# A change to a kernel

A Trainium2 kernel in raw Bass. Each change is traced through the code before it is run; then its result is given, and at the end why.

## The inputs

From the reference program:

~~~python
D_MODEL = 1024
BATCH = 1
SEQ = 512
DEPTH = 1
HEAD_DIM = 64
SB_HEADS = 8
SA_HEADS = 8
SA_KV_HEADS = 2
IDX_HEADS = 8
IDX_DIM = 32
TOPK_MAX = 256
Q_BLOCK = 128
D_FF = 4 * D_MODEL
EPS = 1e-6
SB_W = SB_HEADS * HEAD_DIM
SA_QW = SA_HEADS * HEAD_DIM
SA_KVW = SA_KV_HEADS * HEAD_DIM
IDX_QW = IDX_HEADS * IDX_DIM
SPLIT_SIZES = (SB_W, SB_W, SB_W, SA_QW, SA_KVW, SA_KVW, IDX_QW, IDX_DIM, IDX_HEADS, D_MODEL, D_MODEL)
PROJ_W = SB_W * 3 + SA_QW + 2 * SA_KVW + IDX_QW + IDX_DIM + IDX_HEADS + 2 * D_MODEL
kernel_name = "hybrid_stickbreak_dsa_gated_block"
_drawn_inputs = setup_inputs
def setup_inputs(seed: int = 0) -> dict:
    key = jax.random.key(seed)
    ks = jax.random.split(key, 16)
    L = DEPTH
    def nrm(k, shape, fan_in):
        return jax.random.normal(k, shape, jnp.float32) * (fan_in ** -0.5)
    def gain(k, shape):
        return 1.0 + 0.02 * jax.random.normal(k, shape, jnp.float32)
    return {
        "x": jax.random.normal(ks[0], (BATCH, SEQ, D_MODEL), jnp.float32),
        "norm_mix": gain(ks[1], (L, D_MODEL)),
        "w_in": nrm(ks[2], (L, D_MODEL, PROJ_W), D_MODEL),
        "q_norm_sb": gain(ks[3], (L, HEAD_DIM)),
        "k_norm_sb": gain(ks[4], (L, HEAD_DIM)),
        "q_norm_sa": gain(ks[5], (L, HEAD_DIM)),
        "k_norm_sa": gain(ks[6], (L, HEAD_DIM)),
        "w_branch_sb": nrm(ks[7], (L, SB_W, D_MODEL), SB_W),
        "w_branch_sa": nrm(ks[8], (L, SA_QW, D_MODEL), SA_QW),
        "w_out": nrm(ks[9], (L, D_MODEL, D_MODEL), D_MODEL),
        "norm_mlp": gain(ks[10], (L, D_MODEL)),
        "w_ff1": nrm(ks[11], (L, D_MODEL, D_FF), D_MODEL),
        "w_ff2": nrm(ks[12], (L, D_FF, D_MODEL), D_FF),
    }
def setup_inputs(seed=0):
    import zlib
    import numpy as np
    out = dict(_drawn_inputs(seed))
    spreads = {}
    factors = {'q_norm_sb': 8.0, 'k_norm_sb': 8.0, 'q_norm_sa': 8.0, 'k_norm_sa': 8.0, 'norm_mlp': 3.367}
    for name, (base, spread) in spreads.items():
        noise = np.random.default_rng([zlib.crc32(name.encode()), seed]).standard_normal(out[name].shape)
        drawn = base * np.exp(spread * noise) if base else spread * noise
        out[name] = __import__('jax').numpy.asarray(drawn.astype(out[name].dtype))
    for name, factor in factors.items():
        out[name] = (out[name] * factor).astype(out[name].dtype)
    return out
~~~

## The kernel

This version passes the check below. Parts that the changes do not touch are left out, as marked.

~~~python
from contextlib import ExitStack
import concourse.bass as bass
from concourse import mybir
ALU = mybir.AluOpType
ACT = mybir.ActivationFunctionType
AX = mybir.AxisListType
F32 = mybir.dt.float32
F32R = mybir.dt.float32r
I32 = mybir.dt.int32
BF16 = mybir.dt.bfloat16
P = 128
S = 512
D = 1024
FF = 4 * D
TB = S // P
KD = D // P
HD = 64
SBH = 8
SAH, SAKV = 8, 2
GQ = SAH // SAKV
IXH, IXD = 8, 32
TOPK = min(256, S // 4)
EPS = 1e-6
MASKED = -1e30
TAKEN = -3e38
C_QSB, C_KSB, C_VSB, C_QSA, C_KVI = 0, 512, 1024, 1536, 2048
C_KW = 2560
C_GATE = 2600
RAW, CUT, SLAB = 4, 2, 2048
GROUPS = [C_KVI, C_QSB, C_KSB, C_QSA, C_VSB]
KVI, QSB, KSB, QSA, VSB = range(5)
SL_PROJ = 0
SL_GATE = SL_PROJ + 2 * len(GROUPS)
SL_BR = SL_GATE + 8
SL_OUT = SL_BR + 4
SL_FF = SL_OUT + 4
FG = 8
A11, S2, A12, S1, S4, S3, A22 = range(7)
HI = [A11, A12, S1, S2, S3, S4, A22]
LAST_BANK = [0, 1, 4, 5, 6, 7, 2, 3, 0]
OUT_PARTS = [(u % TB, 512 * (u // TB), 512 * (u // TB) + 512) for u in range(7)] + [(3, 512, 768), (3, 768, 1024)]
ZCOL = [0, 512, 1024, 896]
ZW = 1280
WARM = (4, 3)
def block_kernel(nc, x, norm_mix, w_in, q_norm_sb, k_norm_sb, q_norm_sa, k_norm_sa,
                 w_branch_sb, w_branch_sa, w_out, norm_mlp, w_ff1, w_ff2, out):
    ctx = ExitStack()
    with ctx:
        def sb(name, shape, dt, where=ctx):
            return where.enter_context(nc.sbuf_tensor(name, shape, dt))
        def sem(name):
            return ctx.enter_context(nc.semaphore(name))
        early = ExitStack()
        kv_sb = sb("kv_sb", [P, 2, 4, S], F32, early)
        kT_sb, v_sb = kv_sb[:, 0], kv_sb[:, 1]
        k_sa = sb("k_sa", [P, S], F32, early)
        v_sa = sb("v_sa", [P, TB, P], F32, early)
        lg = sb("lg", [P, 2, ZW], F32, early)
# ... lines 59 to 88 left out
        oT_sb = qo_sb[:, 0::2, :]
        qT_sa = sb("qT_sa", [P, 4, S], F32)
        ident = sb("ident", [P, P], F32)
        const_f = sb("const_f", [P, 3, P], F32)
# ... lines 93 to 114 left out
        def slot(j, n=1):
            return gates[:, j:j + n, :].rearrange("p a b -> p (a b)")
        x_tok = gates[:, 0:8, :].rearrange("p (m a) b -> p m (a b)", m=TB)
        xres = x_tok
        SQ = 8
# ... lines 120 to 128 left out
        b11, b12, b21, b22 = (r.rearrange("p (j n c) -> p n j c", j=2, n=2)[:, n] for r in raw_w for n in (0, 1))
        def pair(t):
            return t.rearrange("p (j c) -> p j c", j=2)
        t1, t2 = (pair(qT_sa[:, 2 * j:2 * j + 2, :].rearrange("p a b -> p (a b)")) for j in (0, 1))
        t3, t4 = pair(slot(10, 2)), t2
        right = {A11: b11, S2: t2, A12: b21, S1: t1, S4: b22, S3: t3, A22: t4}
        zsum = [slot(8), slot(9)]
        home3 = [(pair(cut3_hi[:, a:a + 1024]), pair(cut3_lo[:, a:a + 1024])) for a in (0, 1024)] + [
            (pair(home_hi[:, :]), pair(home_lo[:, :]))]
        home4 = [(pair(cut_hi[:, s, a:a + 1024]), pair(cut_lo[:, s, a:a + 1024])) for s in range(2) for a in (0, 1024)]
        home = [home3[j] for j in (1, 2, 0, 1, 2, 0, 2)]
        last_right = [b11, b21, b12, b22]
# ... lines 141 to 156 left out
        MOFF = [0, 128, 384, 768]
        topmask = [topm[:, MOFF[b]:MOFF[b] + (b + 1) * P] for b in range(TB)]
        weights = [gates[:, a:a + 3, :].rearrange("p a b -> p (a b)")[:, 0:ZW] for a in (8, 11)]
        sa_s = [lg_flat[:, j * S:(j + 1) * S] for j in range(4)]
        sa_bias = [qo_sb[:, 2 * j + 1, :] for j in range(4)]
        pT = [kv_sb[:, j].rearrange("p a b -> p (a b)").rearrange("p (g i r t) -> p g i r t", g=SAKV, i=4, r=2)
              for j in range(2)]
        ps = ctx.enter_context(nc.psum_tensor("ps", [P, 8 * S], F32))
        def bank(j, a=0, b=S):
            return ps[:, j * S + a:j * S + b]
# ... lines 167 to 222 left out
        tri_done = sem("tri_done")
# ... lines 224 to 231 left out
        bias_done = sem("bias_done")
        s_done = sem("s_done")
        smax_done = sem("smax_done")
        p_done = sem("p_done")
        pn_done = sem("pn_done")
# ... lines 237 to 270 left out
        def rows(w, r0, nk, c0, nc_):
            return w[r0:r0 + nk * P, c0:c0 + nc_].rearrange("(k p) c -> p k c", p=P)
        x_d = x[0]
        win, wsb, wsa, wout, wf1, wf2 = w_in[0], w_branch_sb[0], w_branch_sa[0], w_out[0], w_ff1[0], w_ff2[0]
        def slab_source(i):
            if i < SL_GATE:
                g, half = divmod(i - SL_PROJ, 2)
                return [(0, P, 4, rows(win, half * 512, 4, GROUPS[g], 512))]
            if i < SL_BR:
                return [(0, P, 8, rows(win, 0, 8, C_GATE + 256 * (i - SL_GATE), 256))]
            if i < SL_OUT:
# ... lines 282 to 285 left out
                return [(64 * g, 64, 4, wsa[256 * g:256 * g + 256, c0:c0 + 512].rearrange("(r d) c -> d r c", d=HD))
                        for g in range(SAKV)]
            n, half = divmod(i - SL_OUT, 2)
            return [(0, P, 4, rows(wout, half * 512, 4, n * 512, 512))]
        def slab_arrived(i):
            n = sum(len(slab_source(j)) for j in range(i % RAW, i + 1, RAW))
            return raw_in[i % RAW], 16 * n
        def slab_used(i):
            if i < SL_GATE:
                g, half = divmod(i - SL_PROJ, 2)
                return (proj_done, 4 * g + 4) if half or g == 0 else (half_done, g)
            if i < SL_BR:
                return gate_done, 2 * (i - SL_GATE) + 2
            if i < SL_OUT:
                return br_done, 4 * (i - SL_BR) + 4
            n, half = divmod(i - SL_OUT, 2)
            return (wo_done, 4 * n + 4) if half or n == 1 else (half_done, len(GROUPS))
        def ff_arrived(j, g):
            return raw_in[(SL_FF + j) % RAW], 16 * g + slab_arrived(SL_FF - RAW + j)[1] + 16
        def ff_slab(n, half):
            if isinstance(n, int) and n == 0 and half == 0:
                return cut3_hi[:, :], cut3_lo[:, :]
            return cut_hi[:, half, :], cut_lo[:, half, :]
        def prod_end(g, q):
            return 14 * g + 2 * q + 2
        def cut_slot(i, part, k, nk):
            w = SLAB // nk
            return part[:, i % CUT, k * w:(k + 1) * w]
        def act_cut(i, part=0, parts=1):
            if part == 0:
                nc.scalar.wait_ge(*slab_arrived(i))
                if i >= CUT:
                    nc.scalar.wait_ge(*slab_used(i - CUT))
            w = SLAB // parts
            cut = nc.scalar.activation(cut_slot(i, cut_hi, part, parts), raw[:, i % RAW, part * w:(part + 1) * w], ACT.Copy)
            if part == parts - 1:
                cut.then_inc(hi_done, 1)
        def dve_cut(i, part=0, parts=1):
            nc.vector.wait_ge(hi_done, i + 1)
            w = SLAB // parts
            cut = nc.vector.tensor_tensor(cut_slot(i, cut_lo, part, parts), raw[:, i % RAW, part * w:(part + 1) * w],
                                          cut_slot(i, cut_hi, part, parts).bitcast(F32), ALU.subtract)
            if part == parts - 1:
                cut.then_inc(lo_done, 1)
        def stationary_weights(i, k, nk, col, dst, rhs_hi, rhs_lo, start, stop):
            w_hi = cut_slot(i, cut_hi, k, nk)[:, col:col + P]
            w_lo = cut_slot(i, cut_lo, k, nk)[:, col:col + P]
            nc.tensor.matmul(dst, w_hi, rhs_hi, start=start, stop=False)
            nc.tensor.matmul(dst, w_hi, rhs_lo, start=False, stop=False)
            return nc.tensor.matmul(dst, w_lo, rhs_hi, start=False, stop=stop)
        def moving_weights(i, k, dst, l_hi, l_lo, start, stop):
            w_hi, w_lo = cut_slot(i, cut_hi, k, 4), cut_slot(i, cut_lo, k, 4)
            nc.tensor.matmul(dst, l_hi, w_hi, start=start, stop=False)
            nc.tensor.matmul(dst, l_hi, w_lo, start=False, stop=False)
            return nc.tensor.matmul(dst, l_lo, w_hi, start=False, stop=stop)
        def proj_bank(g, m):
            return (0, 1, 6, 7)[m] if g == VSB else m
        def gate_bank(f):
            return 6 if f == 0 or f >= 8 and f % 2 else 7
        def sa_head(n):
            r, g = divmod(n % 8, SAKV)
            return GQ * g + r
        block = ctx.enter_context(nc.Block())
        @block.sync
        def _(sp):
            def load(i):
                if i >= RAW:
                    sp.wait_ge(lo_done, i - RAW + 1)
                if i == RAW + 1:
                    sp.wait_ge(half_cut, 2)
                for p0, np_, nk, src in slab_source(i):
                    dst = raw[p0:p0 + np_, i % RAW, :].rearrange("p (k c) -> p k c", k=nk)
                    sp.dma_start(dst, src).then_inc(raw_in[i % RAW], 16)
            sp.dma_start(x_tok[:, 0, :], x_d[0:P, :]).then_inc(x_in[0], 16)
            def load_half(i, hf):
                dst = raw[:, i, :].rearrange("p (k c) -> p k c", k=4)
                sp.dma_start(dst[:, 2 * hf:2 * hf + 2, :], rows(win, 512 * i + 256 * hf, 2, GROUPS[KVI], 512)
                             ).then_inc(raw_in[i] if hf else half_in[i], 16)
            load_half(0, 0)
            sp.dma_start(x_tok[:, 1, :], x_d[P:2 * P, :]).then_inc(x_in[1], 16)
            load_half(0, 1)
            load_half(1, 0)
            load_half(1, 1)
            for m in range(2, TB):
                sp.dma_start(x_tok[:, m, :], x_d[m * P:(m + 1) * P, :]).then_inc(x_in[m], 16)
            for j, g in enumerate((q_norm_sb, k_norm_sb, q_norm_sa, k_norm_sa)):
                sp.dma_start(gain_rows[j:j + 1, :].rearrange("o (a b) -> o a b", b=HD),
                             g.unsqueeze(1).to_broadcast([1, 2, HD])).then_inc(gains_in, 16)
            sp.dma_start(kw_raw, rows(win, 0, 8, C_KW, 40)).then_inc(kw_in, 16)
            for i in range(2, 6):
                load(i)
            sp.wait_ge(kix_out, 1)
            for quad in range(4):
                p = slice(IXD * quad, IXD * quad + IXD)
                sp.dma_start(k_in[p, :], k_parts[quad % 2][0:IXD, :].bitcast(F32)).then_inc(ix_stacked, 16)
            sp.wait_ge(tr_out, 4)
            for quad in range(4):
                p = slice(IXD * quad, IXD * quad + IXD)
                for h in range(4):
                    sp.dma_start(q_in[p, h::4, :],
# ... lines 386 to 393 left out
            def load_f(n, half):
                j = (SL_FF + half) % RAW
                sp.dma_start(raw[:, j, :].rearrange("p (k c) -> p k c", k=8),
                             wf1[:, bass.ds(512 * n + 256 * half, 256)].rearrange("(k p) c -> p k c", p=P)
                             ).then_inc(raw_in[j], 16)
            def load_w(n, half):
                j = (SL_FF + 2 + half) % RAW
                sp.dma_start(raw[:, j, :].rearrange("p (j c) -> p j c", j=2),
                             wf2[bass.ds(512 * n, 512), :].rearrange("(j h p) c -> h p j c", h=2, p=P)[half]
                             ).then_inc(raw_in[j], 16)
# ... lines 404 to 413 left out
            def load_round(g, f0=True, rest=True):
                if f0:
                    sp.wait_ge(f_lo, 2 * g + 3)
                    load_f(g + 2, 0)
                if rest:
                    sp.wait_ge(r_lo, 7 * g + 1)
                    load_w(g + 1, 0)
                    if f0:
                        sp.wait_ge(f_lo, 2 * g + 4)
                        load_f(g + 2, 1)
                    sp.wait_ge(r_lo, 7 * g + 5)
                    load_w(g + 1, 1)
# ... lines 426 to 434 left out
        def _(pool):
            count = [0]
            def link(ins):
                count[0] += 1
                ins.then_inc(pool_self, 1)
                pool.wait_ge(pool_self, count[0])
            pool.memset(minus_half[:, :], -0.5)
            pool.memset(one_row, 1.0).then_inc(one_row_made, 1)
# ... lines 443 to 452 left out
            def rows_rsqrt(m):
                pool.wait_ge(row_sq, m + 1)
                link(pool.tensor_scalar(row_ms[:, m:m + 1], row_ss[:, m:m + 1], 1.0 / D, EPS, ALU.mult, ALU.add))
                pool.tensor_tensor(row_r[:, m:m + 1], row_ms[:, m:m + 1], minus_half[:, 0:1],
                                   ALU.pow).then_inc(row_ready, 1)
# ... lines 458 to 488 left out
            for n in range(32):
                b, w = n // 8, (n // 8 + 1) * P
                bias = sa_bias[n % 4][:, 0:w]
                if n == 4:
                    for i in range(SL_GATE + 2, SL_GATE + 5):
# ... lines 494 to 497 left out
                if n >= 4:
                    pool.wait_ge(smax_done, n - 3)
                if n % 8 == 0:
                    if b:
# ... lines 502 to 504 left out
                else:
                    pool.wait_ge(bias_done, n)
                    pool.tensor_scalar(bias, sa_bias[(n - 1) % 4][:, 0:w], 2.0 ** (sa_head(n - 1) - sa_head(n)), None,
                                       ALU.mult).then_inc(bias_done, 1)
            for f in range(8):
# ... lines 510 to 513 left out
            def left_low(g, q):
                pool.wait_ge(l_hi, 7 * g + HI.index(q) + 1)
                return pool.tensor_tensor(left_lo[:, q], left[q], left_hi[:, q].bitcast(F32), ALU.subtract).then_inc(l_lo, 1)
# ... lines 517 to 534 left out
            for c in range(4):
                pool.wait_ge(hid_hi, c + 1)
                pool.tensor_tensor(left_lo[:, c], pair(hid[:, c, :]), left_hi[:, c].bitcast(F32), ALU.subtract).then_inc(hid_lo, 1)
        @block.scalar
        def _(act):
            A = nc.scalar.activation
            def norm_square(m, src, junk):
                A(junk, src, ACT.Square, accum_out=row_ss[:, m:m + 1]).then_inc(row_sq, 1)
            def norm_hi(u, dst):
                m, hf = divmod(u % 8, 2)
                act.wait_ge(nt_done, u + 1)
                A(dst[:, 4 * hf:4 * hf + 4, m * P:(m + 1) * P],
                  bank(4 + u % 2).rearrange("p (a b) -> p a b", a=4), ACT.Copy).then_inc(nt_hi, 1)
            def act_half(i):
                act.wait_ge(half_in[i], 16)
                A(cut_slot(i, cut_hi, 0, 2), raw[:, i, 0:SLAB // 2], ACT.Copy).then_inc(half_hi, 1)
            act.dma_start(mix_row, norm_mix).then_inc(mix_row_in, 16)
            nc.scalar.preload_act_table_set("natural_log_exp_and_others")
            for m in range(TB):
# ... lines 554 to 557 left out
                if m == 0:
                    act_half(0)
                elif m == 1:
                    norm_hi(0, a_hi)
                    act.wait_ge(raw_in[0], 16)
# ... lines 563 to 579 left out
            def square(n):
                g, m = divmod(n, TB)
                act.wait_ge(proj_done, n + 1)
                if n >= 1:
                    act.wait_ge(ss_done, n)
                w = P if g == KVI else S
                A(slot(2)[:, 0:w], bank(m, 0, w), ACT.Square).then_inc(sq_done, 1)
            def turned(n):
                g, m = divmod(n, TB)
                act.wait_ge(tr_done, n + 1)
                b, t = 4 + n % 2, slice(m * P, (m + 1) * P)
                if g == KVI:
                    A(k_sa[:, t], bank(b, 0, P), ACT.Copy, scale=gain[:, 3:4])
                    A(q_parts[0][:, :, t], bank(b, P, 3 * P).rearrange("p (a b) -> p a b", a=2),
                      ACT.Copy).then_inc(qix_hi, 1)
                else:
                    dst, gj = {QSB: (q_sb, 0), KSB: (kT_sb, 1), QSA: (qT_sa, 2)}[g]
                    A(dst[:, :, t], bank(b).rearrange("p (a b) -> p a b", a=4), ACT.Copy,
                      scale=gain[:, gj:gj + 1]).then_inc(tr_out, 1)
            def index_start():
                act.wait_ge(wT_done, 1)
                A(w_tok[:, :, :], bank(7, 0, TB * IXH).rearrange("p (a b) -> p a b", a=TB), ACT.Copy,
                  scale=IXH ** -0.5).then_inc(w_ready, 1)
                act.wait_ge(ix_stacked, 20 * 16)
                A(q_stack[:, 0:4, :], q_in[:, 0:4, :], ACT.Copy).then_inc(ix_ready, 1)
            def index_relus(part, cut=None):
                for u in range(4 * part, 4 * part + 4):
                    w = (u // 8 + 2) * P
                    act.wait_ge(rel_done, u + 1)
                    if u >= 2:
                        act.wait_ge(score_done, u - 1)
                    A(rel[u % 2][:, 0:w], bank(6 + u % 2, 0, w), ACT.Relu, scale=IXD ** -0.5).then_inc(relu_done, 1)
                    if cut is not None:
                        act_cut(cut, u % 4, 4)
# ... lines 614 to 638 left out
            def zset(h):
                return ps[:, 3 * (h % 2) * S:3 * (h % 2) * S + ZW]
            def decay(h):
                act.wait_ge(z_done, h + 1)
                if h >= 2:
                    act.wait_ge(tri_done, h - 1)
                buf = lg[:, h % 2, :]
                A(buf, zset(h), ACT.Abs).then_inc(act_self, 1)
                act.wait_ge(act_self, 2 * h + 1)
                A(buf, buf, ACT.Exp, scale=-1.0).then_inc(act_self, 1)
            def log_of_decay(h):
                buf = lg[:, h % 2, :]
                act.wait_ge(act_self, 2 * h + 2)
                A(buf, buf, ACT.Ln, bias=1.0).then_inc(ln_done, 1)
            def gate_out(f):
                act.wait_ge(gate_done, f + 1)
                A(gates[:, f, :], bank(gate_bank(f)), ACT.Exp, scale=-1.0).then_inc(gate_exp, 1)
            glns = [0]
            def gate_sigmoid(f):
                act.wait_ge(gate_exp, f + 1)
                A(gates[:, f, :], gates[:, f, :], ACT.Ln, bias=1.0).then_inc(gate_ln, 1)
                glns[0] += 1
                act.wait_ge(gate_ln, glns[0])
                A(gates[:, f, :], gates[:, f, :], ACT.Exp, scale=-1.0).then_inc(gsb_ready if f < 8 else gsa_ready, 1)
# ... lines 663 to 680 left out
            for n in range(32 + 2):
                if n < 32:
                    w, j = (n // 8 + 1) * P, n % 4
                    act.wait_ge(smax_done, n + 1)
                    A(sa_s[j][:, 0:w], sa_s[j][:, 0:w], ACT.Exp, bias=snmax[:, j:j + 1], scale=-1.0,
                      accum_out=sum_p[:, j:j + 1]).then_inc(p_done, 1)
                if n >= 2:
# ... lines 688 to 707 left out
            for c in range(8):
                if c == 4:
                    act.wait_ge(osa_out, 8)
                A(b_hi[:, c, :], (oT_sb if c < 4 else qT_sa)[:, c % 4, :], ACT.Copy).then_inc(o_hi, 1)
            gate_out(15)
            gate_sigmoid(15)
# ... lines 714 to 724 left out
            def f_high(n, half):
                act.wait_ge(*ff_arrived(half, n))
                A(ff_slab(n, half)[0], raw_f[half], ACT.Copy).then_inc(f_hi, 1)
# ... lines 728 to 740 left out
            def ff1_bank(c, first):
                return bank(2) if first and c == 2 else bank(6 + c % 2)
            def relu(n, c, first=False):
                act.wait_ge(f1_done, 4 * n + c + 1)
                if not first:
                    act.wait_ge(s_made, 4 * (n - 1) + (3 if c % 2 == 0 else 4))
                    act.wait_ge(l_lo, 7 * (n - 1) + (1 if c % 2 == 0 else 7))
                A(hid[:, c, :], ff1_bank(c, first), ACT.Relu).then_inc(f1_relu, 1)
            def left_high(n, q, first=False):
                if q in (A11, A12, A22):
                    act.wait_ge(f1_sq, 4 * n + 4)
                else:
                    act.wait_ge(s_made, 4 * n + q_made[q])
                if not first:
                    act.wait_ge(prod_done, prod_end(n - 1, q))
                A(left_hi[:, q], left[q], ACT.Copy).then_inc(l_hi, 1)
# ... lines 757 to 759 left out
            def right_high(g, q, first=False):
                if q in (A11, A12, S4):
                    act.wait_ge(*ff_arrived(2 if q == A11 else 3, g))
                else:
                    act.wait_ge(t_made, 4 * g + t_turn[q])
                if first and q in (A11, A12):
                    act.wait_ge(f1_done, 2)
                elif not (first and q == S2):
                    back, user = home_of[q]
                    act.wait_ge(prod_done, prod_end(g + back, user))
                A(home[q][0], right[q], ACT.Copy).then_inc(r_hi, 1)
            def hidden_high(c):
                act.wait_ge(f1_sq, 4 * (FG - 1) + c + 1)
                act.wait_ge(prod_done, prod_end(FG - 2, c))
                A(left_hi[:, c], pair(hid[:, c, :]), ACT.Copy).then_inc(hid_hi, 1)
            def last_high(u):
                act.wait_ge(*ff_arrived(2 + u % 2, FG - 1))
                if u < 2:
                    act.wait_ge(f1_done, 4 * (FG - 1) + 2)
                else:
                    act.wait_ge(prod_done, prod_end(FG - 2, (S1, S3)[u - 2]))
                A(home_last[u][0], last_right[u], ACT.Copy).then_inc(last_hi, 1)
# ... lines 782 to 803 left out
            def act_round_end(g):
                act.wait_ge(f1_done, 4 * (g + 1) + 2)
                f_high(g + 2, 0)
                right_high(g, S3)
                relu(g + 1, 2)
                right_high(g, A22)
                right_high(g + 1, A11)
                relu(g + 1, 3)
                left_high(g + 1, A11)
            def act_last_end(g):
                last_high(0)
                hidden_high(1)
                right_high(g, S3)
                relu(g + 1, 2)
                last_high(1)
                last_high(2)
                hidden_high(2)
                right_high(g, A22)
                last_high(3)
                relu(g + 1, 3)
                hidden_high(3)
# ... lines 825 to 832 left out
        def _(dve):
            count = [0]
            def link(ins):
                count[0] += 1
                ins.then_inc(dve_self, 1)
                dve.wait_ge(dve_self, count[0])
            V = nc.vector
            dve.wait_ge(ident_done, 1)
# ... lines 841 to 848 left out
            def norm_scale(m, dst, src, g):
                dve.wait_ge(row_ready, m + 1)
                V.scalar_tensor_tensor(out=dst, in0=src, scalar=row_r[:, m:m + 1], in1=g,
                                       op0=ALU.mult, op1=ALU.mult).then_inc(row_scaled, 1)
            def norm_lo(u, hi, lo):
                m, hf = divmod(u % 8, 2)
                at = (slice(None), slice(4 * hf, 4 * hf + 4), slice(m * P, (m + 1) * P))
                dve.wait_ge(nt_hi, u + 1)
                V.tensor_tensor(lo[at], bank(4 + u % 2).rearrange("p (a b) -> p a b", a=4), hi[at].bitcast(F32),
                                ALU.subtract).then_inc(nt_cut, 1)
            def dve_half(i):
                dve.wait_ge(half_hi, i + 1)
                V.tensor_tensor(cut_slot(i, cut_lo, 0, 2), raw[:, i, 0:SLAB // 2], cut_slot(i, cut_hi, 0, 2).bitcast(F32),
                                ALU.subtract).then_inc(half_cut, 1)
# ... lines 863 to 879 left out
            def topk_steps():
                for b in range(1, TB):
                    dve.wait_ge(causal_done, b)
                    for r in range(TOPK // 8):
                        link(V.max(best8[:, :], topmask[b]))
                        link(V.match_replace(out=topmask[b], in_to_replace=best8[:, :], in_values=topmask[b],
                                             imm_value=TAKEN))
                        yield
                    V.tensor_scalar(topmask[b], topmask[b], TAKEN * 0.5, MASKED, ALU.is_gt, ALU.mult).then_inc(mask_ready, 1)
                    yield
            steps = topk_steps()
            def topk(n):
                for _ in range(n):
                    next(steps, None)
            def head_sums(n):
                g, m = divmod(n, TB)
                nh = 2 if g == KVI else 8
                dve.wait_ge(sq_done, n + 1)
                if n >= 2:
                    dve.wait_ge(hr_done, n - 1)
                V.tensor_reduce(head_ss[:, n % 2, 0:nh], slot(2)[:, 0:nh * HD].rearrange("p (h d) -> p h d", d=HD),
                                AX.X, ALU.add).then_inc(ss_done, 1)
            def head_scaled(n):
                g, m = divmod(n, TB)
                nh = 2 if g == KVI else 8
                if n >= 2:
# ... lines 906 to 933 left out
            for g in range(5):
# ... lines 935 to 940 left out
                if g == QSB:
                    for m in range(TB):
                        dve.wait_ge(qix_hi, m + 1)
                        t = slice(m * P, (m + 1) * P)
                        V.tensor_tensor(q_parts[1][:, :, t], bank(4 + m % 2, P, 3 * P).rearrange("p (a b) -> p a b", a=2),
                                        q_parts[0][:, :, t].bitcast(F32), ALU.subtract).then_inc(tr_out, 1)
# ... lines 947 to 974 left out
                            V.tensor_copy(q_stack[:, 4:8, :], q_in[:, 4:8, :]).then_inc(ix_ready, 1)
                        if g >= KSB:
                            topk(1)
                        head_scaled(4 * g + m)
                else:
                    for m in range(TB):
                        dve.wait_ge(proj_done, 16 + m + 1)
                        V.tensor_copy(v_sb[:, m, :], bank(proj_bank(VSB, m))).then_inc(proj_out, 1)
                        topk((1, 1, 5, 0)[m])
                if g in (KSB, QSA):
                    dve_cut(2 * g + 3)
                if g in (KSB, QSA):
                    topk(4)
            def zset(h):
                return ps[:, 3 * (h % 2) * S:3 * (h % 2) * S + ZW]
            def softplus(h):
                buf = lg[:, h % 2, :]
                dve.wait_ge(ln_done, h + 1)
                link(V.scalar_tensor_tensor(out=buf, in0=zset(h), scalar=0.0, in1=buf, op0=ALU.max, op1=ALU.add))
                for j in (2, 1):
                    here, after = buf[:, ZCOL[j] + P:ZCOL[j] + (4 - j) * P], buf[:, ZCOL[j + 1]:ZCOL[j + 1] + (3 - j) * P]
                    link(V.tensor_tensor(here, here, after, ALU.add))
            def softplus_cut(h):
                buf = lg[:, h % 2, :]
                if h >= 1:
                    dve.wait_ge(tri_done, h)
                link(V.tensor_copy(sp_hi[:, :], buf))
                V.tensor_tensor(sp_lo[:, :], buf, sp_hi[:, :].bitcast(F32), ALU.subtract).then_inc(sp_done, 1)
            def sa_values_out(u):
                b, rp = divmod(u, 2)
                dve.wait_ge(pv_done, u + 1)
                V.tensor_copy(qT_sa[:, 2 * rp:2 * rp + 2, b * P:(b + 1) * P],
                              bank(4 + u % 2, 0, 2 * P).rearrange("p (a b) -> p a b", a=2)).then_inc(osa_out, 1)
            def sa_logits(n):
                w, j = (n // 8 + 1) * P, n % 4
                dve.wait_ge(s_done, n + 1)
                dve.wait_ge(bias_done, n + 1)
                dve.wait_ge(tri_done, 7 if n < 2 else 8)
                if n >= 4:
                    dve.wait_ge(pt_done, n - 3)
                V.tensor_tensor_reduce(out=sa_s[j][:, 0:w], in0=bank(n % 2, 0, w), in1=sa_bias[j][:, 0:w],
                                       scale=-1.0, scalar=3.0e38, op0=ALU.add, op1=ALU.min,
                                       accum_out=snmax[:, j:j + 1]).then_inc(smax_done, 1)
            def pair_out(c):
                dve.wait_ge(av_done, c + 1)
                V.tensor_copy(oT_sb[:, c, :], bank(6)).then_inc(osb_out, 1)
            for c in range(SBH // 2):
                softplus(2 * c)
                softplus_cut(2 * c)
                softplus(2 * c + 1)
                topk(1 if c == 0 else 0)
                softplus_cut(2 * c + 1)
                if c == 0:
                    dve_cut(SL_GATE + 1)
                if c:
                    pair_out(c - 1)
                if c == 3:
                    sa_logits(0)
                    sa_logits(1)
                topk((8, 8, 6, 0)[c])
            for n in range(2, 32 + 2):
                if n == 4:
                    pair_out(3)
                q = n - 2
                w, j = (q // 8 + 1) * P, q % 4
                dve.wait_ge(p_done, q + 1)
                link(V.reciprocal(rcp_l[:, j:j + 1], sum_p[:, j:j + 1]))
                V.tensor_scalar(sa_s[j][:, 0:w], sa_s[j][:, 0:w], rcp_l[:, j:j + 1], None, ALU.mult).then_inc(pn_done, 1)
                if n < 32:
                    sa_logits(n)
                topk(0 if n < 8 else 1 if n < 20 else 60)
                if n % 8 in (5, 6) and n < 32:
                    if n == 5:
                        dve.wait_ge(lo_done, SL_GATE + 5)
                    dve_cut(SL_GATE + 5 + n // 8, n % 8 - 5, 2)
                if n >= 8 and n % 4 == 0:
                    sa_values_out(n // 4 - 2)
            sa_values_out(7)
            for c in range(8):
                dve.wait_ge(o_hi, c + 1)
                V.tensor_tensor(b_lo[:, c, :], (oT_sb if c < 4 else qT_sa)[:, c % 4, :],
                                b_hi[:, c, :].bitcast(F32), ALU.subtract).then_inc(o_cut, 1)
            dve_cut(SL_BR + 1)
# ... lines 1058 to 1070 left out
            def add_to_x(n, m):
                part = xres[:, m, n * 512:(n + 1) * 512]
                return V.tensor_tensor(part, bank(m), part, ALU.add)
# ... lines 1074 to 1079 left out
            def f_low(n, half):
                dve.wait_ge(f_hi, 2 * n + half + 1)
                hi, lo = ff_slab(n, half)
                V.tensor_tensor(lo, raw_f[half], hi.bitcast(F32), ALU.subtract).then_inc(f_lo, 1)
            f_low(0, 0)
            def second_sum(m):
                dve.wait_ge(wo_done, 4 + m + 1)
                add_to_x(1, m).then_inc(wo_out, 1)
            def second_scale(m):
                norm_scale(TB + m, xn2[m % 2], xres[:, m, :], mlp_gain)
            def second_lo(m):
                norm_lo(2 * (TB + m), b_hi, b_lo)
                norm_lo(2 * (TB + m) + 1, b_hi, b_lo)
# ... lines 1093 to 1106 left out
            def ff1_bank(c, first):
                return bank(2) if first and c == 2 else bank(6 + c % 2)
            def square(n, c, first=False):
                dve.wait_ge(f1_relu, 4 * n + c + 1)
                V.scalar_tensor_tensor(out=hid[:, c, :], in0=ff1_bank(c, first), scalar=0.0, in1=hid[:, c, :],
                                       op0=ALU.max, op1=ALU.mult).then_inc(f1_sq, 1)
            def right_low(g, q):
                dve.wait_ge(r_hi, 7 * g + q + 1)
                hi, lo = home[q]
                V.tensor_tensor(lo, right[q], hi.bitcast(F32), ALU.subtract).then_inc(r_lo, 1)
            def t1_t3(g, first=False):
                if not first:
                    dve.wait_ge(r_lo, 7 * (g - 1) + 6)
                    dve.wait_ge(t_made, 4 * (g - 1) + 4)
                dve.wait_ge(*ff_arrived(2, g))
                V.tensor_tensor(t1, b12, b11, ALU.subtract).then_inc(t_made, 1)
                dve.wait_ge(*ff_arrived(3, g))
                V.tensor_tensor(t3, b22, b12, ALU.subtract).then_inc(t_made, 1)
            def t2_made(g, first=False):
                if not first:
                    dve.wait_ge(r_lo, 7 * (g - 1) + 7)
                dve.wait_ge(t_made, 4 * g + 1)
                V.tensor_tensor(t2, b22, t1, ALU.subtract).then_inc(t_made, 1)
            def t4_made(g):
                dve.wait_ge(t_made, 4 * g + 3)
                dve.wait_ge(r_lo, 7 * g + 2)
                V.tensor_tensor(t4, b21, t2, ALU.subtract).then_inc(t_made, 1)
            BANK = {A11: 0, A12: 0, S2: 2, S3: 2, A22: 2, S1: 4, S4: 4}
            PART = {A12: (0, 0), S1: (2, 1), S4: (0, 1), S3: (2, 1), A22: (2, 0)}
            WROTE = {A11: (-1, S2), S2: (0, A11), A12: (-1, A12), S1: (-1, S3), S4: (-1, S4), S3: (0, S1), A22: (-1, A22)}
            def drain(g, q, first=False, last=False):
                back, wrote = WROTE[q]
                for t in range(2):
                    dve.wait_ge(prod_done, prod_end(g, q) - 1 + t)
                    if last and q == A22:
                        dve.wait_ge(z_added, 4 + t + 1)
                    elif not (first and back):
                        dve.wait_ge(drained, 14 * (g + back) + 2 * wrote + t + 1)
                    src = bank(BANK[q] + t)
# ... lines 1146 to 1155 left out
            def add_z(m, n, drains):
                for t in range(2):
                    dve.wait_ge(drained, drains + t + 1)
                    part = xres[:, m + t, n * 512:(n + 1) * 512]
                    V.tensor_tensor(part, part, zsum[t], ALU.add).then_inc(z_added, 1)
# ... lines 1161 to 1182 left out
            def dve_round_end(g, first=False):
                f_low(g + 2, 0)
                t1_t3(g + 1)
                square(g + 1, 2)
                drain(g, S4, first)
                right_low(g, A22)
                drain(g, S3, first)
                t2_made(g + 1)
                right_low(g + 1, A11)
                square(g + 1, 3)
                drain(g, A22, first)
            def last_low(u):
                dve.wait_ge(last_hi, u + 1)
                hi, lo = home_last[u]
                V.tensor_tensor(lo, last_right[u], hi.bitcast(F32), ALU.subtract).then_inc(last_lo, 1)
# ... lines 1198 to 1227 left out
        def _(pe):
            T = nc.tensor
            def norm_turn(m, src):
                pe.wait_ge(row_scaled, m + 1)
                for hf in range(2):
                    u = 2 * m + hf
                    if u >= 2:
                        pe.wait_ge(nt_cut, u - 1)
                    for k in range(4):
                        t = T.transpose(bank(4 + u % 2, k * P, (k + 1) * P),
                                        src[:, (4 * hf + k) * P:(4 * hf + k + 1) * P], ident[:, :])
                    t.then_inc(nt_done, 1)
            def keep_warm(n):
                for _ in range(n):
                    T.matmul(bank(3), ident_b, cold_b[:, :], start=True, stop=True)
# ... lines 1243 to 1250 left out
            def slab_ready(i):
                pe.wait_ge(lo_done, i + 1)
            def project_part(g, half, m, between=None, first=False):
                for k in range(4):
                    kk, t = 4 * half + k, slice(m * P, (m + 1) * P)
                    if first and k == 0:
                        if half:
# ... lines 1258 to 1267 left out
            def project(g, half, index=False):
                slab_ready(SL_PROJ + 2 * g + half)
                for m in range(3 if g == VSB and half else TB):
# ... lines 1271 to 1279 left out
                    if half == 1:
                        mm.then_inc(proj_done, 1)
                    elif m == TB - 1:
                        mm.then_inc(half_done, 1)
                    if half == 0:
                        turn(4 * (g - 1) + m)
            def turn(n):
                g, m = divmod(n, TB)
                pe.wait_ge(proj_out, n + 1)
                if n >= 2:
                    pe.wait_ge(tr_out, n - 1)
                for k in range(3 if g == KVI else 4):
                    t = T.transpose(bank(4 + n % 2, k * P, (k + 1) * P), tok[n % 2][:, k * P:(k + 1) * P], ident[:, :])
                t.then_inc(tr_done, 1)
# ... lines 1294 to 1315 left out
            def index_weights():
                pe.wait_ge(kix_out, 1)
                for m in range(TB):
                    t = T.transpose(bank(7, m * IXH, (m + 1) * IXH), kw_sb[32:40, m * P:(m + 1) * P], ident[32:40, 32:40])
                t.then_inc(wT_done, 1)
            def index_logits(u):
                b, h = u // 8 + 1, u % 8
                if u >= 2:
                    pe.wait_ge(relu_done, u - 1)
                T.matmul(bank(6 + u % 2, 0, (b + 1) * P), q_stack[:, h, b * P:(b + 1) * P],
                         k_stack[:, 0:(b + 1) * P], start=True, stop=True).then_inc(rel_done, 1)
# ... lines 1327 to 1331 left out
            def zt(h, i, t0=None):
                t0 = i if t0 is None else t0
                a = 3 * (h % 2) * S + ZCOL[i]
                return ps[:, a + (t0 - i) * P:a + (4 - i) * P]
            def logits(c):
                if c:
                    pe.wait_ge(a_done, 2 * c)
                for i in range(4):
                    for h in (2 * c, 2 * c + 1):
                        p = slice(64 * (h % 2), 64 * (h % 2) + 64)
                        T.matmul(zt(h, i), kT_sb[p, c, i * P:(i + 1) * P], q_sb[p, c, i * P:S],
                                 start=(i != 3), stop=False, skip_group_check=True)
                for h in (2 * c, 2 * c + 1):
                    for i in range(4):
                        mm = T.matmul(zt(h, i)[:, 0:P], ident_b, mask_b, start=False, stop=False, skip_group_check=True)
                    mm.then_inc(z_done, 1)
            def sum_later(h):
                pe.wait_ge(sp_done, h + 1)
                for i in range(4):
                    for j in range(i, min(i + 2, 4)):
                        a, last = ZCOL[j], j == min(i + 1, 3)
                        if j == 3:
                            mm = T.matmul(zt(h, i, j), tri_f if i == j else below_f, lg[:, h % 2, a:a + P],
                                          start=False, stop=True, skip_group_check=True)
                            continue
                        with_r = tri_r if i == j else ones_r if i == 0 else below_r
                        T.matmul(zt(h, i, j), with_r, sp_hi[:, a:a + (4 - j) * P],
                                 start=False, stop=False, skip_group_check=True)
                        T.matmul(zt(h, i, j), with_r, sp_lo[:, a:a + (4 - j) * P],
                                 start=False, stop=last, skip_group_check=True)
                mm.then_inc(tri_done, 1)
            def weighted_values(c):
                pe.wait_ge(a_done, 2 * c + 2)
                if c == 0:
                    pe.wait_ge(gate_exp, 1)
                else:
                    pe.wait_ge(osb_out, c)
                for i in range(4):
                    for h in (2 * c, 2 * c + 1):
                        p0 = 64 * (h % 2)
                        mm = T.matmul(bank(6, i * P, S)[p0:p0 + 64, :], v_sb[:, i, h * HD:(h + 1) * HD],
                                      weights[h % 2][:, ZCOL[i]:ZCOL[i] + (4 - i) * P], start=(i == 0), stop=(i == 3),
                                      skip_group_check=True)
                mm.then_inc(av_done, 1)
            def gate(f, k0=0, k1=KD):
                i = SL_GATE + f // 2
                if k0 == 0:
                    slab_ready(i)
                    if f < 2:
                        pe.wait_ge(proj_out, 19 + f)
                    elif f < 9:
                        pe.wait_ge(gate_exp, f)
                    elif f == 9:
                        pe.wait_ge(osb_out, 4)
                    else:
                        pe.wait_ge(gate_exp, f - 1)
                for k in range(k0, k1):
                    mm = stationary_weights(i, k, KD, (f % 2) * P, bank(gate_bank(f)), a_hi[:, k, :], a_lo[:, k, :],
                                            start=(k == 0), stop=(k == KD - 1))
                if k1 == KD:
                    mm.then_inc(gate_done, 1)
            def sa_scores(pair):
                b, r = divmod(pair, GQ)
                if pair:
                    pe.wait_ge(smax_done, 2 * pair)
                for g in range(SAKV):
                    p = slice(64 * g, 64 * g + 64)
                    T.matmul(bank(g, 0, (b + 1) * P), qT_sa[p, r, b * P:(b + 1) * P],
                             k_sa[p, 0:(b + 1) * P], start=True, stop=True).then_inc(s_done, 1)
            pe.wait_ge(const_cut, 1)
            pe.wait_ge(tr_out, 16)
            pe.wait_ge(proj_out, 18)
            pe.wait_ge(score_done, 24)
            for c in range(SBH // 2):
                logits(c)
                if c == 0:
                    project_part(VSB, 1, 3).then_inc(proj_done, 1)
                gate(2 * c)
                if c:
                    weighted_values(c - 1)
                gate(2 * c + 1, 0, 2)
                sum_later(2 * c)
                gate(2 * c + 1, 2, 6)
                sum_later(2 * c + 1)
                if c == 3:
                    pe.wait_ge(a_done, 7)
                    sa_scores(0)
                gate(2 * c + 1, 6, 8)
            weighted_values(3)
            sa_scores(1)
            def sa_turn(n):
                b = n // 8
                pe.wait_ge(pn_done, n + 1)
                if n >= 2:
                    pe.wait_ge(pt_out, n - 1)
                for i in range(b + 1):
                    t = T.transpose(bank(2 + n % 2, i * P, (i + 1) * P), sa_s[n % 4][:, i * P:(i + 1) * P], ident[:, :])
                t.then_inc(pt_done, 1)
            def sa_values(u):
                b = u // 2
                pe.wait_ge(pt_out, 4 * u + 4)
                if u >= 2:
                    pe.wait_ge(osa_out, u - 1)
                for i in range(b + 1):
                    for g in range(SAKV):
                        mm = T.matmul(bank(4 + u % 2, 0, 2 * P)[64 * g:64 * g + 64, :], v_sa[:, i, 64 * g:64 * g + 64],
                                      pT[u % 2][:, g, i], start=(i == 0), stop=(i == b))
                mm.then_inc(pv_done, 1)
            pe.wait_ge(a_done, 8)
            for pair in range(16):
                sa_turn(2 * pair)
                if pair < 14:
                    gate(8 + pair // 2, 4 * (pair % 2), 4 * (pair % 2) + 2)
                else:
                    gate(15, *((0, 2), (2, 3))[pair - 14])
                sa_turn(2 * pair + 1)
                if pair < 14:
                    sa_scores(pair + 2)
                    gate(8 + pair // 2, 4 * (pair % 2) + 2, 4 * (pair % 2) + 4)
                if pair and pair % 2 == 0:
                    sa_values(pair // 2 - 1)
            gate(15, 3, 5)
            sa_values(7)
            gate(15, 5, 8)
            pe.wait_ge(osa_out, 8)
            for q in range(4):
                i = SL_BR + q
                slab_ready(i)
                for j in range(4):
                    if q == 1 and j == 2:
                        pe.wait_ge(gate_exp, 16)
                    if q >= 2:
                        pe.wait_ge(br_out, 4 * (q - 2) + j + 1)
                    for k in range(4):
                        c = 4 * (q % 2) + k
                        if q < 2 and j == 0:
                            pe.wait_ge(o_cut, c + 1)
                        mm = stationary_weights(i, k, 4, j * P, bank(4 * (q % 2) + j), b_hi[:, c, :], b_lo[:, c, :],
                                                start=(k == 0), stop=(k == 3))
                    mm.then_inc(br_done, 1)
            def out_part(n, half, m):
                for k in range(4):
                    kk, t = 4 * half + k, slice(m * P, (m + 1) * P)
                    if n == 0 and m == 0:
                        pe.wait_ge(mg_cut, kk + 1)
                    mm = moving_weights(SL_OUT + 2 * n + half, k, bank(m), a_hi[:, kk, t], a_lo[:, kk, t],
                                        start=(kk == 0), stop=(kk == 7))
                return mm
            slab_ready(SL_OUT)
            pe.wait_ge(br_out, 12)
            for m in range(TB):
                mm = out_part(0, 0, m)
            mm.then_inc(half_done, 1)
# ... lines 1485 to 1498 left out
            def ff1_part(n, c, a, b, into=None):
                w_hi, w_lo = ff_slab(n, c // 2)
                dst = bank(6 + c % 2 if into is None else into, a, b)
                for k in range(KD):
                    w = slice(256 * k + (c % 2) * P, 256 * k + (c % 2) * P + P)
                    T.matmul(dst, w_hi[:, w], b_hi[:, k, a:b], start=(k == 0), stop=False)
                    T.matmul(dst, w_hi[:, w], b_lo[:, k, a:b], start=False, stop=False)
                    mm = T.matmul(dst, w_lo[:, w], b_hi[:, k, a:b], start=False, stop=(k == KD - 1))
                return mm
            def ff1(n, c, a=0):
                if c % 2 == 0:
                    pe.wait_ge(f_lo, 2 * n + c // 2 + 1)
                pe.wait_ge(f1_sq, 4 * n + c - 1)
                ff1_part(n, c, a, S).then_inc(f1_done, 1)
            BANK = {A11: 0, A12: 0, S2: 2, S3: 2, A22: 2, S1: 4, S4: 4}
            BEFORE = {A11: (-1, A12), S2: (-1, A22), S1: (-1, S4), A12: (0, A11), S4: (0, S1), S3: (0, S2), A22: (0, S3)}
# ... lines 1515 to 1544 left out
            def pe_round(g, first=False):
                ff1(g + 1, 0)
                product(g, A11, first)
                product(g, S2, first)
                ff1(g + 1, 1)
                product(g, A12, first)
                product(g, S1, first)
                ff1(g + 1, 2)
                product(g, S4, first)
                product(g, S3, first)
                ff1(g + 1, 3)
                product(g, A22, first)
# ... lines 1557 to 1560 left out
            for v, (m, c0, c1) in enumerate(OUT_PARTS):
# ... lines 1562 to 1564 left out
                if u in (4, 5):
                    pe.wait_ge(f1_sq, 4 * (FG - 1) + u - 1)
                elif u == 8:
                    pe.wait_ge(x_final, 1)
                else:
# ... lines 1570 to 1581 left out
_INS = ["x", "norm_mix", "w_in", "q_norm_sb", "k_norm_sb", "q_norm_sa", "k_norm_sa",
        "w_branch_sb", "w_branch_sa", "w_out", "norm_mlp", "w_ff1", "w_ff2"]
_OUTS = [((1, S, D), "float32")]
def kernel(**inputs):
# ... lines 1586 to 1591 left out
    for name in _INS:
        a = _np.ascontiguousarray(inputs[name])
        arrays[f"in_{name}_dram"] = a
        args.append(nc.dram_tensor(f"in_{name}_dram", a.shape, _mybir.dt.from_np(a.dtype), kind="ExternalInput").ap())
    for i, (shape, dtype) in enumerate(_OUTS):
        dt = _mybir.dt.from_np(_np.dtype(dtype))
        args.append(nc.dram_tensor(f"out_{i}_dram", shape, dt, kind="ExternalOutput").ap())
# ... lines 1599 to 1603 left out
~~~

## The check

Each version is built for the chip and then run in the instruction-level simulator with its race detector on. The run must end, and the outputs must be finite and agree with the reference within bounds. A version can fail by a data race, a semaphore race, a deadlock, NaN or inf, wrong values, a read of memory that it has not written, or a refusal by the build. The simulator fills memory that was never written with NaN and refuses most reads of bytes that still belong to an earlier tile. The race detector takes semaphore waits and drains, with what follows from them, as order. Queue order serves between TensorE's matmuls and transposes, except in the row-tile case below; on another engine it does not order a compute instruction's write after an earlier compute instruction's read, whatever the distance. It also counts as data races, when nothing orders them, two engines on one PSUM bank and 32-partition quadrant, reads included; two matmuls from different row tiles of one tiling mode into one bank and quadrant; and two Pool instructions in which different Q7 cores both read or both write the same 16 partitions, the cores being counted from each operand's start partition. A wait on an engine's compute instruction covers its earlier compute instructions. Most reads of SBUF or PSUM bytes last written under another tensor's name are refused, padding included.

## Change 1, to the kernel above

~~~diff
--- before.py
+++ after.py
@@ -342,6 +342,10 @@
             return (0, 1, 6, 7)[m] if g == VSB else m
         def gate_bank(f):
             return 6 if f == 0 or f >= 8 and f % 2 else 7
+        def score_bank(n):
+            b, r = divmod(n // 2, GQ)
+            a = (r * P, r % 2 * 2 * P, 0, 0)[b]
+            return bank(n % 2, a, a + (b + 1) * P)
         def sa_head(n):
             r, g = divmod(n % 8, SAKV)
             return GQ * g + r
@@ -1012,7 +1016,7 @@
                 dve.wait_ge(tri_done, 7 if n < 2 else 8)
                 if n >= 4:
                     dve.wait_ge(pt_done, n - 3)
-                V.tensor_tensor_reduce(out=sa_s[j][:, 0:w], in0=bank(n % 2, 0, w), in1=sa_bias[j][:, 0:w],
+                V.tensor_tensor_reduce(out=sa_s[j][:, 0:w], in0=score_bank(n), in1=sa_bias[j][:, 0:w],
                                        scale=-1.0, scalar=3.0e38, op0=ALU.add, op1=ALU.min,
                                        accum_out=snmax[:, j:j + 1]).then_inc(smax_done, 1)
             def pair_out(c):
@@ -1390,14 +1394,15 @@
                                             start=(k == 0), stop=(k == KD - 1))
                 if k1 == KD:
                     mm.then_inc(gate_done, 1)
-            def sa_scores(pair):
-                b, r = divmod(pair, GQ)
-                if pair:
-                    pe.wait_ge(smax_done, 2 * pair)
-                for g in range(SAKV):
-                    p = slice(64 * g, 64 * g + 64)
-                    T.matmul(bank(g, 0, (b + 1) * P), qT_sa[p, r, b * P:(b + 1) * P],
-                             k_sa[p, 0:(b + 1) * P], start=True, stop=True).then_inc(s_done, 1)
+            def sa_scores(first, count=1):
+                if first:
+                    pe.wait_ge(smax_done, 2 * first)
+                for pair in range(first, first + count):
+                    b, r = divmod(pair, GQ)
+                    for g in range(SAKV):
+                        p = slice(64 * g, 64 * g + 64)
+                        T.matmul(score_bank(2 * pair + g), qT_sa[p, r, b * P:(b + 1) * P],
+                                 k_sa[p, 0:(b + 1) * P], start=True, stop=True).then_inc(s_done, 1)
             pe.wait_ge(const_cut, 1)
             pe.wait_ge(tr_out, 16)
             pe.wait_ge(proj_out, 18)
@@ -1415,10 +1420,9 @@
                 sum_later(2 * c + 1)
                 if c == 3:
                     pe.wait_ge(a_done, 7)
-                    sa_scores(0)
+                    sa_scores(0, 4)
                 gate(2 * c + 1, 6, 8)
             weighted_values(3)
-            sa_scores(1)
             def sa_turn(n):
                 b = n // 8
                 pe.wait_ge(pn_done, n + 1)
@@ -1446,7 +1450,10 @@
                     gate(15, *((0, 2), (2, 3))[pair - 14])
                 sa_turn(2 * pair + 1)
                 if pair < 14:
-                    sa_scores(pair + 2)
+                    if pair in (2, 4):
+                        sa_scores(pair + 2, 2)
+                    elif pair >= 6:
+                        sa_scores(pair + 2)
                     gate(8 + pair // 2, 4 * (pair % 2) + 2, 4 * (pair % 2) + 4)
                 if pair and pair % 2 == 0:
                     sa_values(pair // 2 - 1)
~~~

### Trace

**Step 1. The hunks in order.**
- New helper `score_bank(n)` returns `bank(n % 2, a, a + (b + 1) * P)`. It sets the PSUM columns of banks 0 and 1.
- `sa_logits(n)` on VectorE reads `in0=score_bank(n)` instead of `bank(n % 2, 0, w)`. Its waits on `s_done`, `bias_done`, `tri_done` and `pt_done` are unchanged.
- `sa_scores(first, count=1)` on TensorE waits once, `smax_done >= 2 * first`, then writes `count` pairs. Each matmul increments `s_done`.
- At `c == 3`, `sa_scores(0, 4)` replaces `sa_scores(0)`.
- The `sa_scores(1)` after `weighted_values(3)` is removed.
- In the pair loop, pairs 2 and 4 call `sa_scores(pair + 2, 2)`, pairs 6 to 13 call `sa_scores(pair + 2)`, and pairs 0, 1, 3 and 5 call nothing.

**Step 2. Columns and shapes.** For n = 0 to 7 the pair is 0 to 3, b = 0, r = 0 to 3, and a = 0, 128, 256, 384 with width 128. For pairs 4 to 7, b = 1 and a = 0, 256, 0, 256 with width 256. For pairs 8 to 11 the width is 384 at a = 0; for 12 to 15 it is 512 at a = 0. No slice leaves its bank, and each width equals `w = (n // 8 + 1) * P`. The matmul writes `(b + 1) * P` columns from `k_sa[p, 0:(b + 1) * P]`, the same size. Writer and reader both index with 2·pair + g, so addresses agree. Bank n % 2 = g as before.

**Step 3. Coverage and order of scores.** Pairs 0–3 come from the `c == 3` call, 4–5 at pair 2, 6–7 at pair 4, then 8 to 15 at pairs 6 to 13. All 16 pairs appear once and in order, so `s_done` reaches n + 1 exactly when score n is written. The total stays 32.

**Step 4. Does `start=True` on a shared bank harm a neighbour's scores?** Pair 1's matmul with `start=True` clears has_written bits over bank 0. The Trainium skill's PSUM page says that only bits are cleared and the data elsewhere in the bank stays. Each score is one K = 64 matmul with `stop=True`, so nothing accumulates later. The values survive.

**Step 5. Row tiles.** g = 0 uses SBUF partitions 0–63 and bank 0; g = 1 uses 64–127 and bank 1. Within one bank all score matmuls share one row tile, so two different row tiles never meet in a bank through these calls.

**Step 6. Could the batch deadlock?** `sa_scores(0, 4)` has no `smax_done` wait. `sa_scores(4, 2)` waits `smax_done >= 8`, meaning `sa_logits(7)` in VectorE iteration n = 7. That needs `pt_done >= 4`, given by `sa_turn(3)` at pair 1, and `s_done >= 8`, given by the first batch. TensorE at pair 2 has passed `sa_turn(5)`, which needs `pn_done` 6, made at the start of iteration n = 7. `sa_scores(6, 2)` waits `smax_done >= 12`, `sa_logits(11)`, which needs `pt_done >= 8` from `sa_turn(7)` at pair 3 and `s_done >= 12` from the pair-2 batch. `sa_values_out(0)` at n = 8 needs `sa_values(0)` at the end of pair 2, which waits only for progress made through n = 7. For pair 6, `sa_scores(8)` waits 16, that is `sa_logits(15)`, and `s_done` is 16 after the pair-4 batch. No cycle shows in the printed lines.

**Step 7. First write into banks 0 and 1 against the stick-breaking heads.** `zset(6)` is banks 0–2. Before `sa_scores(0, 4)` TensorE waits `a_done >= 7`, and `sum_later(6)` is its own earlier work. Columns 128–512 of banks 0 and 1 belong to `zset(6)` as well, and that bank-wide wait covers them as it covered columns 0–128.

**Step 8. Which waits went with the removed calls?** Before, `sa_scores(1)` had `pe.wait_ge(smax_done, 2)`, and each later pair p waited `smax_done >= 2 * p`. Each pair's writes therefore followed the VectorE reads of the pair before it. Now pairs 1, 2, 3, 5 and 7 have no wait on `smax_done` of their own. The columns are disjoint, so no bytes are overwritten. Is the bank itself shared at one time?

First batch on TensorE:
- pair 0, g 0: bank 0 columns 0–128, `s_done` 1
- pair 0, g 1: bank 1 columns 0–128, `s_done` 2
- pair 1, g 0: bank 0 columns 128–256, `s_done` 3
- pair 1, g 1: bank 1 columns 128–256, `s_done` 4
- pairs 2 and 3: `s_done` 5 to 8

VectorE at `c == 3` runs `sa_logits(0)`, which waits `dve.wait_ge(s_done, 1)`, `bias_done >= 1` and `tri_done >= 7`. It then reads bank 0, columns 0–128, on all 128 partitions. The score matmuls write all 128 output partitions, since the stationary operand `qT_sa[p, r, b * P:(b + 1) * P]` has 128 columns. After `s_done` reaches 1, TensorE goes on to pair 1, g 0 in bank 0 with nothing to hold it.

**Step 9. Does another wait order the read after those writes?** `s_done >= 1` covers only the first matmul and earlier ones. `tri_done >= 7` comes from `sum_later(6)`, before the batch. `bias_done` comes from the Pool engine, and part of the Pool code before that loop is left out; the printed lines for n = 0 show no wait on a later TensorE semaphore. Ahead of `sa_logits(0)` on VectorE, `pair_out(2)` waits `av_done >= 3`, from `weighted_values(2)`, also earlier. In the other direction TensorE has no `smax_done` wait inside the batch. So the read by `sa_logits(0)` of bank 0 and the write of pair 1, g 0 into bank 0 are unordered, on the same four quadrants.

**Step 10. Does disjointness excuse it?** The Trainium skill's PSUM page says a TensorE write and a VectorE read on one bank and quadrant collide even at disjoint columns, and advises guarding by bank × quadrant and not by address. The check likewise counts two engines on one bank and quadrant as a data race.

**Step 11. Remaining places.** `sa_logits(1)` reads bank 1 after `s_done >= 2` while pair 1, g 1 may write bank 1. At pair 2, `sa_logits(8)` waits `s_done >= 9` and reads bank 0 columns 0–256 while pair 5, g 0 writes columns 256–512. Pairs 6 and 7 repeat it. The single calls from pair 8 on keep the wait `smax_done >= 2 * first` and are clean.

**Step 12. Weighing.** Addresses, values, coverage and progress all hold. The fault is the missing order between TensorE's later batched score writes and VectorE's reads of the same bank, met first with `sa_logits(0)` against pair 1 in bank 0. It does not depend on byte overlap, and no printed wait closes it. The forecast is a data race of the PSUM bank kind, reported at the first batch.

Verdict before the run: it fails with a data race (chance of passing: 4 in 100).

### Result

The version failed with a data race.

~~~text
PsumBankConflict: PSUM bank conflict (core 0): DVE READ(ps) and the earlier PE WRITE(ps) both use PSUM bank 0, partitions 0-31, and nothing orders them: the earlier instruction is PE instruction #1003 and engine DVE is only synchronized with PE instructions through #997.
Prior Instruction I-4109 :  PE Matmult out=[dt.float32@ps_set+384:[[4096, 128], [1, 128]]] in=[dt.float32@k_sa_set:[[512, 64], [1, 128]], dt.float32@qT_sa_set+1536:[[2048, 64], [1, 128]]] start_tensor_calc=True stop_tensor_calc=True tile_size=(64, 128) tile_position=(0, 0)  update:S[s_done]++1
Current Instruction I-2085 : DVE TENSOR_TENSOR_REDUCE_ADD_MIN wait:S[tri_done]>=7 out=[dt.float32@lg_set:[[2560, 128], [1, 128]], dt.float32@snmax_set:[[4, 128], [1, 1]]] in=[dt.float32@ps_set:[[4096, 128], [1, 128]], dt.float32@qo_sb_set+512:[[4096, 128], [1, 128]], 300000000000000000000000000000000000000, -1] isa_opcode=174 verify=True op_name=TENSOR_TENSOR_REDUCE_ADD_MIN rd1_en=True subdim=0 shape=CustomDveShape.TTSS imm2=0.0 row=1 perf_max=0 stateful=False 
~~~

## Why change 1 failed

Another version passed the same check. Against the failing version:

~~~diff
--- before.py
+++ after.py
@@ -1011,7 +1011,7 @@
                               bank(4 + u % 2, 0, 2 * P).rearrange("p (a b) -> p a b", a=2)).then_inc(osa_out, 1)
             def sa_logits(n):
                 w, j = (n // 8 + 1) * P, n % 4
-                dve.wait_ge(s_done, n + 1)
+                dve.wait_ge(s_done, 8 if n < 8 else n // 4 * 4 + 4 if n < 16 else n + 1)
                 dve.wait_ge(bias_done, n + 1)
                 dve.wait_ge(tri_done, 7 if n < 2 else 8)
                 if n >= 4:
~~~

The cause is the batched call `sa_scores(0, 4)`. It drops the per-pair wait on `smax_done`, while `sa_logits(n)` still waits only `s_done >= n + 1`.

Pairs 0 to 3 write columns 0, 128, 256 and 384 of banks 0 and 1. The message's write, `ps_set+384`, is pair 3, g 0, in bank 0. The read takes 128 columns at `ps_set` with bias `qo_sb_set+512`, so it is `sa_logits(0)`. `s_done >= 1` covers PE #997, the first score. #1003 is the seventh score matmul, six later, and no wait orders it with the read. The bytes are disjoint.

The rule deciding the case is the message's, and the PSUM skill page has it too: a TensorE write and a VectorE read may not share a bank and quadrant unordered, even at disjoint columns.

In the passing kernel, each pair p after the first waited `smax_done` of 2 * p before writing.

The repair changes the `s_done` wait to 8 for n < 8, 12 for n = 8 to 11, 16 for n = 12 to 15, and n + 1 after. Each read now follows its whole batch, and the next batch's `smax_done` wait follows those reads. This cures it.

The page measured `PSUM_COLLISION` and wrong reads on trn2 when such accesses overlap, so a chip would be harmed whenever the two meet in time; not run here.

The trace in hindsight. Steps 8 to 10 decided it: the batch lost its inner waits, `s_done >= 1` covers one matmul, and disjoint columns do not help.

One detail differs. Step 12 says "met first with `sa_logits(0)` against pair 1 in bank 0"; the message names the write at `ps_set+384`, which is pair 3, g 0. Pair 1's write is unordered with that read as well, so the cause stands.

Step 9 rested partly on left-out Pool lines for `bias_done`. The message settles this: DVE is synchronized with PE only through #997.

Step 11's further conflicts, in the batches of pairs 4–5 and 6–7, follow from the code but were not reported. The passing version removes them with waits of 12 and 16.

To carry over. When several TensorE writes to one PSUM bank are batched behind a single wait, check that every VectorE read of that bank waits for the last write of the batch, not only for its own columns.
